# A change to a kernel

A Trainium2 kernel in raw Bass. Each change is traced through the code before it is run; then its result is given, and at the end why.

## The inputs

From the reference program:

~~~python
D_MODEL = 1024
BATCH = 1
SEQ = 256
DEPTH = 1
GRID_W = 64
CTX_LEN = 256
N_MOD = 6
NORM_EPS = 1e-6
MIX_WIDTH = D_MODEL
RET_HEADS = 4
RET_WIDTH = MIX_WIDTH // 2
RET_DV = RET_WIDTH // RET_HEADS
RET_DK = RET_DV // 2
RET_CHUNK = 128
DIFF_HEADS = 4
DIFF_WIDTH = MIX_WIDTH - RET_WIDTH
DIFF_DV = DIFF_WIDTH // DIFF_HEADS
DIFF_D = DIFF_DV // 2
Q_BLOCK = 128
ROPE_DIM = RET_DK
ROPE_BASE = 10000.0
RET_QK_COLS = RET_HEADS * RET_DK
IN_SPLITS = (RET_QK_COLS, 2 * RET_QK_COLS, 2 * RET_QK_COLS + RET_WIDTH, 2 * RET_QK_COLS + 2 * RET_WIDTH, 2 * RET_QK_COLS + 2 * RET_WIDTH + DIFF_WIDTH, 2 * RET_QK_COLS + 2 * RET_WIDTH + 2 * DIFF_WIDTH)
IN_COLS = 2 * RET_QK_COLS + 2 * RET_WIDTH + 3 * DIFF_WIDTH
PEER_HEADS = 8
PEER_NKEYS = 128
PEER_N_EXPERTS = PEER_NKEYS * PEER_NKEYS
PEER_QDIM = 256
PEER_HALF = PEER_QDIM // 2
PEER_TOPK = 16
PEER_BLOCK = 128
D_PLE = 256
D_MIX = 2 * D_MODEL
GM_WIDTH = D_MIX // 2
GM_HEADS = 8
GM_HEAD_DIM = GM_WIDTH // GM_HEADS
def setup_inputs(seed=0):
    out = dict(first_inputs(seed))
    for name, value in second_inputs(seed + 1).items():
        if name != "x":
            out[name + "_2"] = value
    return out
def setup_inputs(seed=0):
    import zlib
    import numpy as np
    out = dict(_drawn_inputs(seed))
    spreads = {}
    factors = {'norm1_g': 8.0,
     'norm2_g': 8.0,
     'ret_norm_g': 8.0,
     'diff_qk_norm_g': 8.0,
     'diff_lambda': 5.666,
     'diff_norm_g': 31.422,
     'peer_w_query': 3.233,
     'peer_sub_keys': 3.243,
     'peer_u': 3.617,
     'peer_v': 3.233,
     'gm_ln_g_2': 91.11,
     'gm_ln_b_2': 200.0,
     'conv_b_2': 29.878,
     'ple_norm_2': 200.0,
     'ple_b_gate_2': 200.0,
     'ffn1_norm_2': 8.0,
     'mix_norm_2': 4.573,
     'gm_b_s_2': 28.2,
     'gm_out_norm_2': 8.0,
     'dt_bias_2': 3.046,
     'a_log_2': 4.511,
     'd_skip_2': 52.971,
     'ssm_norm_2': 8.0,
     'ffn2_norm_2': 8.0,
     'p_2': 2.884,
     'ple_w_gate_2': 4.152,
     'ple_w_proj_2': 2.893}
    for name, (base, spread) in spreads.items():
        noise = np.random.default_rng([zlib.crc32(name.encode()), seed]).standard_normal(out[name].shape)
        drawn = base * np.exp(spread * noise) if base else spread * noise
        out[name] = __import__('jax').numpy.asarray(drawn.astype(out[name].dtype))
    for name, factor in factors.items():
        out[name] = (out[name] * factor).astype(out[name].dtype)
    return out
~~~

## The kernel

This version passes the check below. Parts that the changes do not touch are left out, as marked.

~~~python
from contextlib import ExitStack
import numpy as np
import concourse.bass as bass
from concourse import mybir
F32 = mybir.dt.float32
F32R = mybir.dt.float32r
BF16 = mybir.dt.bfloat16
U32 = mybir.dt.uint32
ALU = mybir.AluOpType
ACT = mybir.ActivationFunctionType
AXX = mybir.AxisListType.X
MUL, ADD, SUB, MAX, MIN, EQ = ALU.mult, ALU.add, ALU.subtract, ALU.max, ALU.min, ALU.is_equal
# ... lines 13 to 17 left out
HF = CH // 2
NH = 4
AHEAD = 3
# ... lines 21 to 29 left out
def offsets(spec):
    at, out = 0, {}
# ... lines 32 to 36 left out
ROFF, NROW = offsets(ROWS)
# ... lines 38 to 41 left out
    def wait_ge(self, sem, value):
        if self.passed.get(sem.name, 0) < value:
            self.passed[sem.name] = value
            self.e.wait_ge(sem, value)
# ... lines 46 to 48 left out
    def did(self, ins, sem=None):
        sem = self.own if sem is None else sem
        self.given[sem.name] = self.given.get(sem.name, 0) + 1
        self.prev = (sem, self.given[sem.name])
        return ins.then_inc(sem, 1)
def bc(ap, axis, n):
    a = ap.unsqueeze(axis)
# ... lines 56 to 63 stand in the diff
    j = h - (2 * NU - NG)
    return range(16 * j // NG, 16 * (j + 1) // NG) if j >= 0 else range(0)
PEER_U, PEER_V = {}, {}
def peer_order():
    order = [("u", c) for c in range(NU)]
# ... lines 69 to 72 left out
    return order
for _n, (_k, _c) in enumerate(peer_order()):
    (PEER_U if _k == "u" else PEER_V)[_c] = U_PEER + 2 * _n
def ffn_at(base, c):
# ... lines 77 to 168 stand in the diff
    while n < min(split + AHEAD + (u in ORD), len(SPLIT)):
        needed = range(u, 2 * (SPLIT[n] // 2 - NRAW) + 2)
        if any(w < U_OUT1 and HALVES[w][0] == "mod" for w in needed):
# ... lines 172 to 174 left out
REACH = [reach(u) if u <= U_OUT1 else min(ORD[u] + AHEAD + 1, len(SPLIT)) for u in range(U_END)]
def win_tables():
    evac, n = {}, 0
# ... lines 178 to 187 left out
    bank = win_bank(p, i)
    return max([WIN_EVAC[q, j] for q in range(p) for j in tiles_of(GROUPS[q]) if win_bank(q, j) == bank], default=0)
# ... lines 190 to 196 stand in the diff
def turned_at(j, i, k):
    return 16 * j + 8 * i + k + 1
# ... lines 199 to 205 stand in the diff
            return es.enter_context(nc.sbuf_tensor(name, [128, *shape], dt))
        def sem(name):
            return es.enter_context(nc.semaphore(name))
        PB = [es.enter_context(nc.psum_tensor(f"pb{i}", [128, 512], F32)) for i in range(8)]
# ... lines 210 to 212 left out
        HX = sb("HX", 2, 8, 256, dt=F32R)
        HC = sb("HC", 2, 8, 256, dt=F32R)
        cols = sb("cols", NCOL)
        rows = sb("rows", NROW)
        x = sb("x", 2, 1024)
        x_keep = nc.dram_tensor("x_keep", (128, 2048), F32).ap()
        modT = sb("modT", 48, 2)
        sm = sb("sm", 64)
        fsc = sb("fsc", 3, 256)
        AW = 26000
        ar = sb("ar", AW)
        def col(name):
            return cols[:, COFF[name][0]:COFF[name][1]]
# ... lines 226 to 228 left out
        class Arena:
            def __init__(self, at=0):
                self.at = at
            def get(self, *shape, dt=None):
                n = 1
                for s in shape:
                    n *= s
                v = ar[:, self.at:self.at + n]
                self.at += n
                assert self.at <= AW, self.at
                if dt is not None:
                    v = v.bitcast(dt)
                if len(shape) == 2:
                    v = v.rearrange("p (a b) -> p a b", a=shape[0])
                if len(shape) == 3:
# ... lines 244 to 250 stand in the diff
                                              sem("s_keys"))
        s_std = sem("s_std")
        s_tr, s_f, s_fh, s_fl = sem("s_tr"), sem("s_f"), sem("s_fh"), sem("s_fl")
        s_nd, s_nt, s_nf, s_nh, s_nl, s_eps = (sem("s_nd"), sem("s_nt"), sem("s_nf"), sem("s_nh"), sem("s_nl"),
                                               sem("s_eps"))
        s_t0 = sem("s_t0")
# ... lines 257 to 262 stand in the diff
            sem("s_win"), sem("s_wev"), sem("s_sqk"), sem("s_qn"), sem("s_qs"), sem("s_qk"), sem("s_rk"), sem("s_ht"),
# ... lines 264 to 290 left out
        def landed(u):
            n = u // 2
            return s_raw[n % NRAW], 16 * (n // NRAW + 1)
# ... lines 294 to 297 left out
        def used(u):
            return ORD[u] + 1
        def read(u):
# ... lines 301 to 307 stand in the diff
            pair = (w_hi[:, ORD[u] % NH, :], w_lo[:, ORD[u] % NH, :])
            return pair if pat is None else [p.rearrange(pat, **kw) for p in pair]
        a1 = Arena()
        ctx = a1.get(2, 1024)
# ... lines 312 to 314 left out
        msk = a1.get(4, 1024)
        kTd = a1.get(4, 512)
        PT = a1.get(2, 1024)
        yv = a1.get(2, 1024)
        dist = a1.get(4, 512)
# ... lines 320 to 327 left out
        crow_ctx, scr, junk = msk[:, 0, :], msk[:, 1, :], msk[:, 2, :]
# ... lines 329 to 336 left out
        rs = sm[:, 58:62]
        epsc = sm[:, 56:57]
        part, root_ = sb_[:, 0:2], sb_[:, 2:4]
# ... lines 340 to 346 stand in the diff
        s1, s2 = yv[:, 0, 0:512], yv[:, 1, 0:512]
        r8 = sa[:, 0:8]
        sqk = [PT[:, 0, 0:512], PT[:, 0, 512:1024]]
        dg4 = PT[:, 1, 0:512].rearrange("p (i t) -> p i t", i=4)
# ... lines 351 to 367 left out
        S = a5.get(16, 128)
# ... lines 369 to 471 left out
        def hl(k, i):
            return [HX[:, s_, k, i * 128:(i + 1) * 128] for s_ in range(2)]
        def cl(k, i):
            return [cat[k // 8][:, s_, k % 8, i * 128:(i + 1) * 128] for s_ in range(2)]
# ... lines 476 to 486 stand in the diff
            k = n - TB_U
            H_ = cat[k // 8]
            return H_[:, 0, k % 8, :], H_[:, 1, k % 8, :], col("catg")[:, k:k + 1], None
# ... lines 490 to 501 left out
        def bank_of(n):
            for first, banks in ((TB_Y, (4, 5, 6, 7)), (TB_U, (4, 5, 6, 7)), (TB_RET, (4, 5)),
                                 (TB_DIFF, (6, 7))):
                if n >= first:
# ... lines 506 to 523 stand in the diff
                    e.dma_start(skeep, keys_d).then_inc(s_keys, 16)
                if n == U_QUERY // 2 + 4:
                    e.wait_ge(s_res, result(N_PEER, 1, 1))
                    e.dma_start(x_keep, x[:, :, :].rearrange("p i d -> p (i d)")).then_inc(s_xkeep, 16)
# ... lines 528 to 533 stand in the diff
                e.dma_start(raw[:, n % NRAW, :], wall[n]).then_inc(s_raw[n % NRAW], 16)
            for i in range(2):
                for hf in range(2):
                    s_ = slice(hf * 512, (hf + 1) * 512)
                    e.wait_ge(s_fin, 2 * i + hf + 1)
                    e.dma_start(out_d[i * 128:(i + 1) * 128, s_], gt[:, i, s_]).then_inc(s_out, 16)
            e.wait_ge(s_out, 64)
        def tensor_program(e):
            t = Engine(e, s_used)
            def mm(o, l, r, start, stop):
                return e.matmul(o, l, r, start=start, stop=stop, skip_group_check=True)
# ... lines 545 to 548 left out
            def block(n, src, nt=2):
                b, old = bank_of(n)
                if old is not None:
                    t.wait_ge(s_fl, old + 1)
                for i in range(nt):
                    ins = e.transpose(PB[b][:, i * 128:(i + 1) * 128], src(i), ident)
                t.did(ins, s_tr)
            def mod_block(n):
                u = HALF_OF["mod", n]
# ... lines 558 to 583 stand in the diff
                    i0 = (i % 2) * 128
                    for kk in range(2):
                        k = 2 * hh + kk
                        ins = mm3(o, [src[:, s_, k, i0:i0 + 128] for s_ in range(2)], [v_[:, kk, c0:512] for v_ in wv],
# ... lines 588 to 592 left out
            def head_turn(bank, srcs):
                for j, s_ in enumerate(srcs):
                    ins = e.transpose(PB[bank][:, j * 128:(j + 1) * 128], s_, ident)
                t.did(ins, s_ht)
            for name, n, *more in FRONT:
# ... lines 598 to 616 stand in the diff
# ... lines 617 to 725 left out
            def row_of(first, ones, dg, banks):
                for k in range(8):
                    yield
                    t.wait_ge(s_dg, first + k + 1)
                    t.did(mm(PB[banks[k // 4]][:, (k % 4) * 128:(k % 4 + 1) * 128], ones, dg[:, k % 2, :], True, True),
                          s_row)
            def row1():
                t.wait_ge(s_ones, 1)
                t.wait_ge(s_fl, TB_RET)
# ... lines 735 to 970 left out
            def y_blocks():
                t.wait_ge(s_yn, 4)
                t.wait_ge(s_fl, TB_Y)
# ... lines 974 to 989 left out
        def scalar_program(e):
            a = Engine(e, s_a)
            made = 0
            def act(out, in_, func, scale=1.0, bias=None, acc=None, sig=None, free=False):
                if not free:
                    a.settle()
                kw = {} if bias is None else {"bias": bias}
# ... lines 997 to 1005 stand in the diff
                        a.wait_ge(s_used, made - NH + 1)
                    act(w_hi[:, made % NH, :], raw_half(w), ACT.Copy, sig=s_hi)
                    made += 1
            def high(n):
                hi, _, gain, shift = block_of(n)
                if shift is None:
# ... lines 1012 to 1018 stand in the diff
                act(t1, t1, ACT.Exp, scale=-1.0, sig=s_spa)
                a.wait_ge(s_sp, 2 * n + 2)
                act(t3, t2, ACT.Ln, sig=s_spa)
            def halves_squared(j, i, scr_):
                for hf in range(2):
                    a.wait_ge(s_res, result(j, i, hf))
                    act(scr_, x[:, i, hf * 512:(hf + 1) * 512], ACT.Square, scale=1.0 / 32,
                        acc=rs[:, 2 * i + hf:2 * i + hf + 1])
# ... lines 1027 to 1032 left out
            def highs(j, i, ks=range(8)):
                for k in ks:
                    if j == N_PEER:
                        if k % 2:
# ... lines 1037 to 1039 left out
                            act(scaled4[:, k % 4, :], norm_bank(j, i, k), ACT.Identity, scale=G2[:, k:k + 1],
                                bias=modT[:, 24 + k, 0:1])
# ... lines 1042 to 1065 left out
            a.wait_ge(s_cols, 16)
            act(c2, c2, ACT.Silu, sig=s_c2)
# ... lines 1068 to 1078 stand in the diff
                if name == "gammas":
# ... lines 1080 to 1092 stand in the diff
                    for i in tiles_of(g):
# ... lines 1094 to 1098 left out
                        src = PB[2][:, 256 * (i == 2):256 + 256 * (i == 2)] if narrow else PB[i][:, :]
# ... lines 1100 to 1119 left out
                elif name == "score":
# ... lines 1121 to 1123 left out
                    for p in range(2):
                        m_ = mx[:, 2 * r + p:2 * r + p + 1]
                        a.wait_ge(s_mx, 2 * n + p + 1)
                        act(E[r][p], PB[4 + p][:, :], ACT.Exp, scale=qpos[:, i, 2 * h + p:2 * h + p + 1], bias=m_,
                            acc=sums[:, 2 * r + p:2 * r + p + 1], sig=s_ex)
# ... lines 1129 to 1136 left out
                elif name == "mask":
                    lf, lb = lg[:, n:n + 1], lg[:, 4 + n:5 + n]
                    a.wait_ge(s_dist, 16)
                    a.wait_ge(s_mk, 2 * n + 1)
                    act(msk[:, n, 0:512], mtmp[0], ACT.Exp)
                    act(msk[:, n, 512:1024], dist[:, 2, :], ACT.Exp, scale=lf)
                    if n:
                        a.wait_ge(s_mk, 2 * n)
# ... lines 1145 to 1170 left out
            for c in range(8):
                for m in range(2):
                    ahead(U_QUERY + 2 * c + m)
                a.wait_ge(s_used, used(U_QUERY + 2 * c + 1))
# ... lines 1175 to 1227 left out
            def ffn(base, n0):
                def gate_up(c):
# ... lines 1230 to 1232 left out
                    a.wait_ge(s_used, used(at[0] + 1))
# ... lines 1234 to 1303 left out
            for gi, (dst, f) in enumerate([(m_v, ACT.Gelu), (m_v, ACT.Gelu), (m_u, ACT.Gelu), (m_u, ACT.Gelu),
# ... lines 1305 to 1310 left out
                a.wait_ge(s_used, used(U_IN2 + 4 * gi + 3))
# ... lines 1312 to 1351 left out
        def vector_program(e):
            v = Engine(e, s_v)
            made = 0
            def tt(out, a_, b_, op, sig=None, free=False):
                if not free:
                    v.settle()
                v.did(e.tensor_tensor(out, a_, b_, op), sig)
            def ts(out, a_, c0, c1=None, op0=MUL, op1=None, sig=None):
                v.settle()
                if op1 is None:
                    v.did(e.tensor_scalar(out, a_, c0, None, op0), sig)
                else:
                    v.did(e.tensor_scalar(out, a_, c0, c1, op0, op1), sig)
            def stt(out, a_, s_, b_, op0=MUL, op1=ADD, sig=None, free=False):
                if not free:
                    v.settle()
                v.did(e.scalar_tensor_tensor(out, a_, s_, b_, op0, op1), sig)
# ... lines 1369 to 1374 left out
            def rcp(out, a_, sig=None):
                v.settle()
                v.did(e.reciprocal(out, a_), sig)
            def ahead(u):
                nonlocal made
                while made < REACH[u]:
                    w = SPLIT[made]
                    if w not in LO_POOL:
                        v.wait_ge(s_hi, made + 1)
                        tt(w_lo[:, made % NH, :], raw_half(w), w_hi[:, made % NH, :].bitcast(F32), SUB, sig=s_lov)
                    made += 1
# ... lines 1386 to 1392 stand in the diff
                hi, lo, gain, shift = block_of(n)
                if shift is None:
                    stt(lo, block_bank(n), gain, hi.bitcast(F32), MUL, SUB, sig=s_fl, free=True)
                else:
                    tt(lo, fsc[:, n % 3, :], hi.bitcast(F32), SUB, sig=s_fl, free=True)
            def blocks(first, n):
                for k in range(n):
                    scaled(first + k)
                    if k:
                        low(first + k - 1)
                    yield
                low(first + n - 1)
            def turn(first, n):
                for _ in blocks(first, n):
                    pass
            def softplus(n, out, a_, t1, t2, t3, sign):
# ... lines 1409 to 1416 left out
                tt(t2, t2, out, ADD)
                rcp(t2, t2)
                tt(t3, t3, t2, MUL)
                tt(t3, t3, t1, MUL)
# ... lines 1421 to 1427 stand in the diff
                def difference(k):
# ... lines 1429 to 1444 left out
            def norm(j, last, add):
# ... lines 1446 to 1457 left out
                else:
# ... lines 1459 to 1461 left out
                    norm_lows(j, 0, range(4, 8))
# ... lines 1463 to 1480 stand in the diff
                red(r_, heads8(sqk[n % 2]))
                ts(r_, r_, 1.0 / 64, EPS, MUL, ADD, sig=s_qn)
                g_ = qkg[:, 0:64] if n < 2 else qkg[:, 64:128]
                tt(heads8(ap), heads8(ap), bc(g_, 1, 8), MUL)
# ... lines 1485 to 1491 left out
            def rope(ap, i, sig):
# ... lines 1493 to 1512 left out
            def maxima(n):
                i, h, r = n // 4, n % 4, n % 2
                for p in range(2):
# ... lines 1516 to 1518 left out
                    ts(m_, m_, qneg[:, i, 2 * h + p:2 * h + p + 1], sig=s_mx)
            def mean_squares(ysq, i, c0, at):
                y_ = yv[:, i, c0:c0 + 512]
# ... lines 1522 to 1537 stand in the diff
                    softplus(0, lg, row("logit"), sa[:, 0:8], sb_[:, 0:8], sc[:, 0:8], -1)
                    ts(lg, lg, -1.0, sig=s_lg)
# ... lines 1540 to 1544 left out
                    tt(lam, sa[:, 0:1], sa[:, 1:2], SUB)
# ... lines 1546 to 1563 stand in the diff
                    v.wait_ge(s_wev, group_done(3 if n < 2 else 4))
                    unit(n, pj(n, 1536, 2048) if n < 2 else pj(n - 2, 2048, 2560))
                elif name == "rope":
                    if n < 2:
                        rope(pj(n, 1536, 2048), n, s_qk)
                    elif n < 4:
                        rope(pj(n - 2, 2048, 2560), n - 2, s_qk)
                    else:
# ... lines 1572 to 1578 stand in the diff
                    maxima(n)
                elif name == "turn" and n == 7:
                    combine(7)
                elif name == "mask":
                    lf, lb = lg[:, n:n + 1], lg[:, 4 + n:5 + n]
                    v.wait_ge(s_dist, 16)
                    ts(mtmp[0], dist[:, 1, :], lb)
                    stt(mtmp[0], dist[:, 0, :], lf, mtmp[0], sig=s_mk)
                    v.wait_ge(s_mka, n + 1)
# ... lines 1588 to 1621 left out
            def row_of(first, colap, dst, dg, banks):
                for k in range(8):
                    if k >= 2 or first:
                        v.wait_ge(s_row, first + max(k - 1, 0))
                    ts(dg[:, k % 2, :], ident, colap(k), sig=s_dg)
                    yield
                v.wait_ge(s_row, first + 8)
# ... lines 1629 to 1638 left out
            steps = row_of(0, lambda k: modT[:, 16 + k, 0:1], gate, dg1, [6, 7])
            for k in range(1, 4):
# ... lines 1641 to 1650 stand in the diff
                    c_ = slice(8 * half_, 8 * half_ + 8)
                    v.settle()
                    for vals, idx, src in jobs:
# ... lines 1654 to 1786 left out
            def ffn(base, n0):
                def gate_up(c):
# ... lines 1789 to 1793 left out
                    v.wait_ge(s_used, used(at[1] + 1))
# ... lines 1795 to 1817 left out
            for c in range(6):
                for m in range(2):
                    ahead(U_XBC + 2 * c + m)
                v.wait_ge(s_used, used(U_XBC + 2 * c + 1))
# ... lines 1822 to 1948 left out
            for i in range(2):
                for g_ in range(2):
                    s_ = slice(g_ * 512, (g_ + 1) * 512)
# ... lines 1952 to 1958 left out
            def added(i):
# ... lines 1960 to 1968 left out
            def gates(i):
                for hf in range(2):
                    s_ = slice(hf * 512, (hf + 1) * 512)
                    tt(gt[:, i, s_], PB[GT_BANK[2 * i + hf]][:, :], big2[:, s_], ADD, sig=s_gt, free=True)
            def gated_rows(i):
                for hf in range(2):
                    s_ = slice(hf * 512, (hf + 1) * 512)
                    v.wait_ge(s_sg2, 2 * i + hf + 1)
# ... lines 1977 to 1983 stand in the diff
                    stt(gt[:, i, s_], x[:, i, s_], root_[:, i:i + 1], big2[:, 1024 + hf * 512:1536 + hf * 512], MUL, MUL,
                        sig=s_fin)
            v.wait_ge(s_t0, N_END + 1)
            gates(0)
            gated_rows(0)
            v.wait_ge(s_used, used(U_PLEG + 7))
# ... lines 1990 to 1993 left out
        def gpsimd_program(e):
            p = Engine(e, s_p)
            made = 0
            def ahead(u):
                nonlocal made
                while made < REACH[u]:
                    w = SPLIT[made]
                    if w in LO_POOL:
                        if w in (U_PEER + 7, U_PEER + 20):
                            p.wait_ge(*LOW[w - 1])
                        p.wait_ge(s_hi, made + 1)
                        p.settle()
                        p.did(e.tensor_tensor(w_lo[:, made % NH, :], raw_half(w),
                                              w_hi[:, made % NH, :].bitcast(F32), SUB), s_lop)
                    made += 1
# ... lines 2009 to 2016 left out
            e.dma_start(big[:, 0:2048], bigrows_d[0:2048].partition_broadcast(128)).then_inc(s_big, 16)
            e.dma_start(gw, gws_d.rearrange("p (h t) -> p h t", h=8)).then_inc(s_gw, 16)
# ... lines 2019 to 2025 left out
            e.dma_start(big2, bigrows_d[2048:4096].partition_broadcast(128)).then_inc(s_big, 16)
            e.dma_start(pT, pT_d.rearrange("p (k t) -> p k t", k=2)).then_inc(s_pt, 16)
# ... lines 2028 to 2043 left out
def kernel(**inputs):
# ... lines 2045 to 2058 left out
    wr = a["w_mod"][0].T.reshape(48, 128, HF)
# ... lines 2060 to 2075 left out
    wall = np.concatenate(chunks)
# ... lines 2077 to 2079 left out
    quarter = 16
# ... lines 2081 to 2107 left out
    dist = np.stack([np.maximum(d, 0), np.maximum(-d, 0), d + 256, 256 - d]).astype(f)
    dist = dist.reshape(4, 2, 128, 256).transpose(2, 0, 1, 3).reshape(128, 2048)
    pT = a["p_2"][0, 0].T.reshape(2, 128, 256).transpose(1, 0, 2).reshape(128, 512)
# ... lines 2111 to 2117 stand in the diff
    aps = [nc.dram_tensor(f"in_{k}", v.shape, F32, kind="ExternalInput").ap() for k, v in arrays.items()]
    out = nc.dram_tensor("out", (256, 1024), F32, kind="ExternalOutput").ap()
    program(nc, *aps, out, wall.shape[0])
    res = run(nc, [{f"in_{k}": v for k, v in arrays.items()}], core_ids=[0])
    return res.results[0]["out"].reshape(1, 256, 1024)
~~~

## The check

Each version is built for the chip and then run in the instruction-level simulator with its race detector on. The run must end, and the outputs must be finite and agree with the reference within bounds. A version can fail by a data race, a semaphore race, a deadlock, NaN or inf, wrong values, a read of memory that it has not written, or a refusal by the build. The simulator fills memory that was never written with NaN and refuses most reads of bytes that still belong to an earlier tile.

## Change 1, to the kernel above

~~~diff
--- before.py
+++ after.py
@@ -56,8 +56,8 @@
     shape = list(a.shape)
     shape[axis] = n
     return a.broadcast_to(shape)
-U_FRONT, U_OUT1, U_QUERY, U_PEER = 0, 72, 80, 96
-U_FFN1, U_XBC, U_IN2, U_OUT2, U_FFN2, U_PLEP, U_PLEG, U_END = 352, 418, 430, 454, 470, 536, 538, 546
+U_FRONT, U_OUT1, U_QUERY, U_PEER = 0, 40, 48, 64
+U_FFN1, U_XBC, U_IN2, U_OUT2, U_FFN2, U_PLEP, U_PLEG, U_END = 320, 386, 398, 422, 438, 504, 506, 514
 NU = 26
 NG = 22
 def blocks_after(h):
@@ -77,92 +77,108 @@
     gate = base if c == 0 else base + 4 + 6 * (c - 1)
     down = base + 8 + 6 * c if c < 10 else base + 64
     return gate, gate + 2, down
-LO_POOL = (set(range(84, 96 + 5)) | set(range(96 + 7, 96 + 12))
-           | set(range(96 + 20, 96 + 25))
-           | set(range(421, 457)))
+LO_POOL = (set(range(U_QUERY, U_PEER + 5)) | set(range(U_PEER + 7, U_PEER + 12))
+           | set(range(U_PEER + 20, U_PEER + 25))
+           | set(range(U_XBC + 3, U_OUT2 + 3)))
 GROUPS = [3, 4, 5, 0, 1, 2]
 def tiles_of(g):
     return [0, 1] if g in (2, 3) else [0, 1, 2, 3]
-MOD_PE = range(6)
-EARLY = [6, 0, 7, 1, 8, 9, 2, 10, 3, 11, 12, 4, 13, 5, 14, 15]
+MOD_PE = [8, 9, 10, 11, 12, 14]
+NMOD = 16
 def front_steps():
     steps = []
-    def mods(a, b):
-        steps.extend(("mod", n) for n in range(a, b))
+    def mods(*ns):
+        steps.extend(("mod", n) for n in ns)
     def win(p, h, *more):
         steps.append(("win", p, h))
         steps.extend(more)
-    for n in EARLY[:8]:
-        mods(n, n + 1)
-    steps.append(("diag", 0))
-    for n in EARLY[8:]:
-        mods(n, n + 1)
-    steps.extend([("xturn", 0), ("gain", 0)])
-    win(0, 0, ("cturn", 0))
-    win(0, 1, ("cturn", 1), ("cturn", 2), ("ctx", 0), ("ctx", 1))
-    win(0, 2, ("cturn", 3), ("ctx", 2), ("ctx", 3))
-    win(0, 3, ("evac", 0), ("ctx", 4), ("ctx", 5))
-    win(1, 0, ("ctx", 6), ("ctx", 7), ("square", 0))
-    mods(16, 18)
-    win(1, 1, ("square", 1), ("unit", 0))
-    mods(18, 19)
-    win(1, 2, ("rope", 0), ("unit", 1), ("gammas", 0))
-    mods(19, 20)
-    win(1, 3, ("evac", 1), ("rope", 1))
-    mods(20, 22)
+    mods(0, 8, 1, 9)
+    steps.extend([("diag", 0), ("xturn", 0)])
+    mods(2)
+    steps.extend([("diag", 1), ("cturn", 0), ("gain", 0), ("rows", 0)])
+    mods(10, 3, 11)
+    steps.extend([("xturn", 1), ("cturn", 1), ("gain", 1), ("rows", 1)])
+    win(0, 0)
+    mods(4, 12, 5, 13)
+    steps.extend([("xturn", 2), ("cturn", 2), ("gain", 2), ("rows", 2)])
+    win(0, 1)
+    mods(6, 14, 7, 15)
+    steps.extend([("xturn", 3), ("cturn", 3), ("gain", 3), ("rows", 3)])
+    win(0, 2)
+    win(0, 3, ("evac", 0))
+    mods(16, 17)
+    win(1, 0, ("square", 0), ("square", 1), ("unit", 0))
+    mods(18)
+    win(1, 1, ("rope", 0), ("unit", 1))
+    mods(19)
+    win(1, 2, ("rope", 1))
+    mods(20, 21)
+    win(1, 3, ("evac", 1), ("gammas", 0))
     win(2, 0, ("square", 2), ("square", 3), ("unit", 2), ("qturn", 0), ("qturn", 1))
-    mods(22, 23)
+    mods(22)
     win(2, 1, ("rope", 2), ("unit", 3), ("qturn", 2), ("qturn", 3))
-    mods(23, 24)
+    mods(23)
     win(2, 2, ("rope", 3), ("square", 4), ("unit", 4))
+    mods(24)
     win(2, 3, ("evac", 2), ("square", 5), ("unit", 5))
+    mods(25)
     win(3, 0, ("kturn", 0), ("kturn", 1))
-    mods(24, 26)
+    mods(26, 27)
     win(3, 1, ("kturn", 2), ("kturn", 3), ("score", 0))
-    mods(26, 27)
+    mods(28)
     win(3, 2, ("score", 1), ("turn", 0))
-    mods(27, 28)
+    mods(29)
     steps.extend([("score", 2), ("weigh", 0), ("turn", 1)])
     win(3, 3, ("evac", 3), ("score", 3), ("weigh", 1), ("turn", 2))
-    mods(28, 30)
+    mods(30, 31)
     steps.extend([("score", 4), ("weigh", 2), ("turn", 3)])
-    win(4, 0, ("score", 5), ("weigh", 3), ("turn", 4), ("mask", 0))
-    mods(30, 31)
+    win(4, 0, ("score", 5), ("weigh", 3), ("turn", 4))
+    mods(32, 33)
     win(4, 1, ("score", 6), ("weigh", 4), ("turn", 5), ("rope", 4))
-    mods(31, 32)
+    mods(34, 35)
     win(4, 2, ("score", 7), ("weigh", 5), ("turn", 6), ("rope", 5))
-    mods(32, 33)
-    win(4, 3, ("evac", 4), ("weigh", 6), ("turn", 7), ("mask", 1))
-    mods(33, 34)
-    win(5, 0, ("rturn", 0), ("weigh", 7), ("mask", 2))
-    win(5, 1, ("rturn", 1), ("mask", 3))
-    mods(34, 36)
-    win(5, 2, ("rscore", 0), ("dnorm", 0))
-    mods(36, 38)
+    mods(36, 37)
+    win(4, 3, ("evac", 4), ("weigh", 6), ("turn", 7))
+    mods(38, 39)
+    win(5, 0, ("rturn", 0), ("weigh", 7), ("mask", 0), ("mask", 1))
+    win(5, 1, ("rturn", 1), ("mask", 2))
+    win(5, 2, ("rscore", 0), ("mask", 3), ("dnorm", 0))
     win(5, 3, ("evac", 5), ("rscore", 1), ("rweigh", 0))
-    mods(38, 40)
-    steps.extend([("added", 1), ("rscore", 2), ("rweigh", 1)])
-    mods(40, 42)
-    steps.extend([("rscore", 3), ("rweigh", 2)])
-    mods(42, 43)
-    steps.extend([("rweigh", 3), ("dblocks", 0)])
-    mods(43, 48)
-    steps.extend([("rnorm", 0), ("added", 2)])
+    steps.extend([("rscore", 2), ("rweigh", 1), ("added", 1)])
+    steps.extend([("rscore", 3), ("rweigh", 2), ("rweigh", 3), ("dblocks", 0), ("rnorm", 0)])
     return steps
 FRONT = front_steps()
-def front_halves():
-    order = [s for s in FRONT if s[0] in ("mod", "win")]
-    first = [s for s in order if s[:2] == ("win", 0)]
-    rest = [s for s in order if s not in first]
-    at = rest.index(("mod", EARLY[12]))
-    return rest[:at] + first + rest[at:]
-HALVES = front_halves()
+HALVES = [s for s in FRONT if s[0] == "win" or (s[0] == "mod" and s[1] < NMOD)]
 assert len(HALVES) == U_OUT1
 HALF_OF = {s: u for u, s in enumerate(HALVES)}
 SPLIT = [u for u in range(U_END) if u >= U_OUT1 or HALVES[u][0] == "win"]
 ORD = {u: n for n, u in enumerate(SPLIT)}
-LO_POOL |= {HALF_OF["win", p, h] for p in (0, 3, 4, 5) for h in range(4)} | set(range(U_QUERY, U_QUERY + 4))
-MOD_V = [s[1] for s in HALVES if s[0] == "mod" and s[1] not in MOD_PE]
+LO_POOL |= {HALF_OF["win", p, h] for p in (0, 3, 4, 5) for h in range(4)}
+GATE2 = range(40, 48)
+MOD_V = [s[1] for s in FRONT if s[0] == "mod" and s[1] not in MOD_PE] + list(GATE2)
+def mod_slot(n):
+    return (n % 4, (n - NMOD) // 4) if n < GATE2[0] else (4 + n % 2, (n - GATE2[0]) // 2)
+def mod_issue():
+    at, u = {}, 0
+    for s in FRONT:
+        if s in HALF_OF:
+            u = HALF_OF[s]
+        elif s[0] == "mod" or s[0] == "mask":
+            at[s] = u
+    for n in GATE2:
+        at["mod", n] = U_OUT1 + (n - GATE2[0]) // 2
+    out, chunk = {}, 0
+    for n in range(NMOD, 48):
+        if n < NMOD + 4:
+            before = HALF_OF["win", 0, 2]
+        elif n in GATE2[:2]:
+            before = at["mask", 3]
+        else:
+            before = at["mod", n - (2 if n in GATE2 else 4)]
+        chunk = max(chunk, (before + 9) // 2)
+        out.setdefault(chunk, []).append(n)
+    return out
+MOD_ISSUE = mod_issue()
 def reach(u):
     split = sum(1 for w in SPLIT if w < u)
     n = split
@@ -190,7 +206,7 @@
 def group_done(g):
     p = GROUPS.index(g)
     return max(WIN_EVAC[p, i] for i in tiles_of(g))
-TB_X, TB_CTX, TB_DIFF, TB_RET, TB_U, TB_Y = 0, 8, 16, 20, 24, 32
+TB_DIFF, TB_RET, TB_U, TB_Y = 16, 20, 24, 32
 N_PEER, N_F1, N_MIX, N_F2, N_PLE, N_END = range(6)
 def result(j, i, half):
     return 4 * j + 2 * i + half + 1
@@ -199,7 +215,7 @@
 def bank_turned(j, i, k):
     return turned_at(j, i, k if i else 7 if j == N_PEER else k // 4 * 4 + 3)
 CTX_AT = {0: -256, 1: 256 - 512, 4: 768 - 2048, 5: 1280 - 2560}
-def program(nc, wall, keys_d, cols_d, rows_d, bigrows_d, crow_d, dist_d, x_d, ctx_d, pT_d, gws_d, out_d, n_chunks):
+def program(nc, wall, keys_d, cols_d, rows_d, bigrows_d, crow_d, wmod_d, dist_d, x_d, ctx_d, pT_d, gws_d, out_d, n_chunks):
     assert n_chunks * 2 == U_END
     with ExitStack() as es:
         def sb(name, *shape, dt=F32):
@@ -244,7 +260,7 @@
                     v = v.rearrange("p (a b c) -> p a b c", a=shape[0], b=shape[1])
                 return v
         s_v, s_a, s_p = sem("s_v"), sem("s_a"), sem("s_p")
-        s_rows, s_cols, s_x, s_dist = sem("s_rows"), sem("s_cols"), sem("s_x"), sem("s_dist")
+        s_rows, s_cols, s_x, s_ctx, s_dist = sem("s_rows"), sem("s_cols"), sem("s_x"), sem("s_ctx"), sem("s_dist")
         s_big, s_gw, s_pt, s_out = sem("s_big"), sem("s_gw"), sem("s_pt"), sem("s_out")
         s_raw = [sem(f"s_raw{i}") for i in range(NRAW)]
         s_hi, s_lov, s_lop, s_used, s_keys = (sem("s_hi"), sem("s_lov"), sem("s_lop"), sem("s_used"),
@@ -257,6 +273,7 @@
         s_xkeep, s_xback = sem("s_xkeep"), sem("s_xback")
         s_res = sem("s_res")
         s_sp, s_spa, s_lg, s_lam, s_lama = sem("s_sp"), sem("s_spa"), sem("s_lg"), sem("s_lam"), sem("s_lama")
+        s_rawm = [sem(f"s_rawm{i}") for i in range(6)]
         s_crow, s_c2, s_modu, s_modv, s_mod = sem("s_crow"), sem("s_c2"), sem("s_modu"), sem("s_modv"), sem("s_mod")
         s_mk, s_mka = sem("s_mk"), sem("s_mka")
         s_win, s_wev, s_sqk, s_qn, s_qs, s_qk, s_rk, s_ht, s_heads = (
@@ -301,7 +318,9 @@
             if u in ORD:
                 return LOW[u]
             n = HALVES[u][1]
-            return (s_modu, MOD_PE.index(n) + 1) if n in MOD_PE else (s_modv, MOD_V.index(n) + 1)
+            return (s_modu, MOD_PE.index(n) + 1) if n in MOD_PE else summed(n)
+        def summed(n):
+            return s_modv, MOD_V.index(n) + 1
         def raw_half(u):
             return raw[:, (u // 2) % NRAW, (u % 2) * HF:(u % 2 + 1) * HF]
         def parts(u, pat=None, **kw):
@@ -340,7 +359,8 @@
         dgn = fsc[:, 2, :].rearrange("p (i t) -> p i t", i=2)
         c2 = col("c2")
         c2v = c2.rearrange("p (k j) -> p k j", j=2)
-        pm = PB[3][:, 0:96].rearrange("p (n j) -> p n j", j=2)
+        pm = [PB[6 + b][:, 0:12].rearrange("p (n j) -> p n j", j=2) for b in range(2)]
+        mod_raw = [msk[:, h, :] for h in range(4)] + [dist[:, 2 * h:2 * h + 2, :].rearrange("p a b -> p (a b)") for h in range(2)]
         G1 = sc[:, 0:16].rearrange("p (k j) -> p k j", j=2)
         G2 = sa[:, 0:8]
         qkg = row("qkg")
@@ -476,11 +496,10 @@
         def y_block(i, k):
             return yv[:, i, k * 128:(k + 1) * 128]
         def block_of(n):
-            if n < TB_CTX:
-                return HX[:, 0, n, :], HX[:, 1, n, :], G1[:, n, 0:1], modT[:, n, 0:1]
             if n < TB_DIFF:
-                k = n - TB_CTX
-                return HC[:, 0, k, :], HC[:, 1, k, :], G1[:, k, 1:2], modT[:, k, 1:2]
+                k, j = n // 4 * 2 + n % 2, n % 4 // 2
+                H_ = HC if j else HX
+                return H_[:, 0, k, :], H_[:, 1, k, :], G1[:, k, j:j + 1], modT[:, k, j:j + 1]
             if n < TB_U:
                 k = n - TB_RET if n >= TB_RET else 4 + n - TB_DIFF
                 return HC[:, 0, k, :], HC[:, 1, k, :], mg[:, k:k + 1], None
@@ -506,18 +525,20 @@
                     return banks[(n - first) % len(banks)], n - len(banks) if n - first >= len(banks) else None
         def block_bank(n):
             if n < TB_DIFF:
-                return PB[4 + n % 8 // 2][:, n % 2 * 256:n % 2 * 256 + 256]
+                return PB[4 + n % 4 // 2][:, n % 2 * 256:n % 2 * 256 + 256]
             return PB[bank_of(n)[0]][:, 0:256]
         def sync_program(e):
             e.dma_start(cols[:, :], cols_d).then_inc(s_cols, 16)
             e.dma_start(crow_ctx, crow_d[1024:2048].partition_broadcast(128)).then_inc(s_crow, 16)
             e.dma_start(crow, crow_d[0:1024].partition_broadcast(128)).then_inc(s_crow, 16)
             for n in range(n_chunks):
+                if n == 1:
+                    e.dma_start(x[:, :, :], x_d.rearrange("(i p) d -> p i d", p=128)).then_inc(s_x, 16)
                 if n == 2:
+                    e.dma_start(ctx, ctx_d.rearrange("(i p) d -> p i d", p=128)).then_inc(s_ctx, 16)
+                if n == 6:
                     e.dma_start(rows[:, :], rows_d.partition_broadcast(128)).then_inc(s_rows, 16)
-                    e.dma_start(x[:, :, :], x_d.rearrange("(i p) d -> p i d", p=128)).then_inc(s_x, 16)
-                    e.dma_start(ctx, ctx_d.rearrange("(i p) d -> p i d", p=128)).then_inc(s_x, 16)
-                if n == 14:
+                if n == 10:
                     e.dma_start(dist, dist_d.rearrange("p (a b) -> p a b", a=4)).then_inc(s_dist, 16)
                 if n == U_QUERY // 2:
                     e.wait_ge(s_pt_, 8)
@@ -528,6 +549,17 @@
                 if n == PEER_V[44] // 2:
                     e.wait_ge(s_w, 24)
                     e.dma_start(x[:, :, :].rearrange("p i d -> p (i d)"), x_keep).then_inc(s_xback, 16)
+                for m in MOD_ISSUE.get(n, []):
+                    place, times = mod_slot(m)
+                    if m < NMOD + 4:
+                        e.wait_ge(*summed(15))
+                        e.wait_ge(s_std, 2)
+                    elif m in GATE2[:2]:
+                        e.wait_ge(s_mk, 8)
+                        e.wait_ge(s_mka, 4)
+                    else:
+                        e.wait_ge(*summed(m - (2 if m in GATE2 else 4)))
+                    e.dma_start(mod_raw[place], wmod_d[m - NMOD]).then_inc(s_rawm[place], 16)
                 if n >= NRAW:
                     for u in (2 * (n - NRAW), 2 * (n - NRAW) + 1):
                         e.wait_ge(*read(u))
@@ -558,26 +590,28 @@
                 w = raw_half(u).rearrange("p (k n) -> p k n", k=8)
                 t.wait_ge(*landed(u))
                 t.wait_ge(s_c2, 1)
+                quarter, q = n % 8 // 2, MOD_PE.index(n)
+                if quarter >= 2:
+                    t.wait_ge(s_mod, quarter - 1)
                 for k in range(8):
-                    ins = mm(pm[:, n, :], w[:, k, :], c2v[:, k, :], k == 0, k == 7)
+                    ins = mm(pm[quarter % 2][:, q, :], w[:, k, :], c2v[:, k, :], k == 0, k == 7)
                 t.did(ins, s_modu)
-            def first_turn(n, src, dg):
-                for i in range(2):
-                    ins = mm(block_bank(n)[:, i * 128:(i + 1) * 128], src[:, i, n % 8 * 128:(n % 8 + 1) * 128],
-                             dg4[:, dg + i, :], True, True)
-                t.did(ins, s_tr)
+            def first_turn(h, src, j):
+                for k in (2 * h, 2 * h + 1):
+                    for i in range(2):
+                        ins = mm(block_bank(4 * h + 2 * j + k % 2)[:, i * 128:(i + 1) * 128], src[:, i, k * 128:(k + 1) * 128],
+                                 dg4[:, 2 * j + i, :], True, True)
+                    t.did(ins, s_tr)
             def projection(p, hh):
                 g, u = GROUPS[p], HALF_OF["win", p, hh]
                 wv = parts(u, "p (k n) -> p k n", k=2)
                 t.wait_ge(*LOW[u])
-                t.wait_ge(s_fl, TB_X + 2 * hh + 2)
+                t.wait_ge(s_fl, 4 * hh + 2)
                 for i in tiles_of(g):
                     if hh == 0 and win_free(p, i):
                         t.wait_ge(s_wev, win_free(p, i))
-                    if hh == 0 and i == 3 and p == 0:
-                        t.wait_ge(s_mod, 1)
                     if i >= 2:
-                        t.wait_ge(s_fl, TB_CTX + 2 * hh + 2)
+                        t.wait_ge(s_fl, 4 * hh + 4)
                     c0 = 256 if (g == 0 and i >= 2) else 0
                     o = PB[win_bank(p, i)][:, 256 * (i == 2):256 + 256 * (i == 2)] if c0 else PB[i][:, :]
                     src = HX if i < 2 else HC
@@ -598,19 +632,21 @@
                 if name == "mod" and n in MOD_PE:
                     mod_block(n)
                 elif name == "xturn":
-                    t.wait_ge(s_x, 32)
+                    t.wait_ge(s_x, 16)
                     t.wait_ge(s_nd, 2)
-                    for k in range(8):
-                        first_turn(TB_X + k, x, 0)
+                    if n:
+                        t.wait_ge(s_f, 2 * n)
+                    first_turn(n, x, 0)
                 elif name == "cturn":
+                    t.wait_ge(s_ctx, 16)
                     t.wait_ge(s_nd, 4)
-                    t.wait_ge(s_f, 2 * n + 2)
-                    for k in (2 * n, 2 * n + 1):
-                        first_turn(TB_CTX + k, ctx, 2)
+                    if n:
+                        t.wait_ge(s_fh, 4 * n)
+                    first_turn(n, ctx, 1)
                 elif name == "win":
                     projection(n, more[0])
                 elif name == "qturn":
-                    t.wait_ge(s_f, 16)
+                    t.wait_ge(s_fl, 16)
                     t.wait_ge(s_qk, 2)
                     if n >= 2:
                         t.wait_ge(s_heads, n - 1)
@@ -997,9 +1033,9 @@
                 if acc is not None:
                     kw["accum_out"] = acc
                 a.did(e.activation(out, in_, func, scale=scale, **kw), sig)
-            def ahead(u):
+            def ahead(u, only=False):
                 nonlocal made
-                while made < REACH[u]:
+                while made < (ORD[u] + 1 if only else REACH[u]):
                     w = SPLIT[made]
                     a.wait_ge(*landed(w))
                     if made >= NH:
@@ -1012,7 +1048,13 @@
                     a.wait_ge(s_tr, n + 1)
                     act(hi, block_bank(n), ACT.Copy, scale=gain, sig=s_fh)
                 else:
-                    a.wait_ge(s_f, n + 1)
+                    if n % 4 < 2:
+                        a.wait_ge(s_f, n // 4 * 2 + n % 4 + 1)
+                    else:
+                        a.wait_ge(s_tr, n // 4 * 4 + 4)
+                        if n >= 3:
+                            a.wait_ge(s_fl, n - 2)
+                        act(fsc[:, n % 3, :], block_bank(n), ACT.Identity, scale=gain, bias=shift)
                     act(hi, fsc[:, n % 3, :], ACT.Copy, sig=s_fh)
             def softplus_parts(n, t1, t2, t3):
                 a.wait_ge(s_sp, 2 * n + 1)
@@ -1068,11 +1110,12 @@
             a.wait_ge(s_crow, 32)
             for r in (crow_ctx, crow):
                 act(r, r, ACT.Silu, sig=s_c2)
-            a.wait_ge(s_x, 32)
-            for i, s in enumerate([x[:, 0, :], x[:, 1, :], ctx[:, 0, :], ctx[:, 1, :]]):
-                act(scr, s, ACT.Square, scale=1.0 / 32, acc=rs[:, i:i + 1])
             a.wait_ge(s_eps, 1)
-            act(rs, rs, ACT.Sqrt, bias=epsc, sig=s_std)
+            for j, (src, here) in enumerate(((x, s_x), (ctx, s_ctx))):
+                a.wait_ge(here, 16)
+                for i in range(2):
+                    act(scr, src[:, i, :], ACT.Square, scale=1.0 / 32, acc=rs[:, 2 * j + i:2 * j + i + 1])
+                act(rs[:, 2 * j:2 * j + 2], rs[:, 2 * j:2 * j + 2], ACT.Sqrt, bias=epsc, sig=s_std)
             def qk_rows(n):
                 return pj(n, 1536, 2048) if n < 2 else pj(n - 2, 2048, 2560)
             for name, n, *more in FRONT:
@@ -1080,13 +1123,12 @@
                     softplus_parts(0, sa[:, 0:8], sb_[:, 0:8], sc[:, 0:8])
                     a.wait_ge(s_lam, 1)
                     act(sa[:, 0:2], sa[:, 0:2], ACT.Exp, sig=s_lama)
-                elif name == "gain":
-                    ahead(HALF_OF["win", 0, 0])
-                    for k in range(8):
-                        high(TB_X + k)
-                elif name == "ctx":
-                    high(TB_CTX + n)
-                elif name == "win" or (name == "mod" and n >= 16):
+                elif name == "rows":
+                    for b in range(4 * n, 4 * n + 4):
+                        high(b)
+                        if b % 4 == 1:
+                            ahead(HALF_OF["win", 0, n], only=True)
+                elif name == "win":
                     ahead(HALF_OF[(name, n, *more)])
                 elif name == "evac":
                     g, u = GROUPS[n], HALF_OF["win", n, 3]
@@ -1386,7 +1428,7 @@
             def scaled(n):
                 _, _, gain, shift = block_of(n)
                 if shift is not None:
-                    v.wait_ge(s_tr, n // 2 * 2 + 2)
+                    v.wait_ge(s_tr, n // 4 * 4 + 2)
                     ts(fsc[:, n % 3, :], block_bank(n), gain, shift, MUL, ADD, sig=s_f)
             def low(n):
                 v.wait_ge(s_fh, n + 1)
@@ -1421,7 +1463,7 @@
                 ts(t1, a_, float(sign), 0.0, MUL, MAX)
                 tt(out, t1, t3, ADD)
             def inverse(j, i):
-                v.wait_ge(s_std, 1 + 2 * j + i + 1)
+                v.wait_ge(s_std, 2 + 2 * j + i + 1)
                 rcp(root_[:, i:i + 1], root_[:, i:i + 1])
                 ts(dgn[:, i, :], ident, root_[:, i:i + 1], sig=s_nd)
             def norm_lows(j, i, ks):
@@ -1463,18 +1505,30 @@
                     inverse(j, 1)
                 norm_lows(j, 1, range(8))
             def mod_block(n):
-                u = HALF_OF["mod", n]
-                w = raw_half(u)
-                v.wait_ge(*landed(u))
-                if n < 16:
+                if n >= NMOD:
+                    place, times = mod_slot(n)
+                    w = mod_raw[place]
+                    v.wait_ge(s_rawm[place], 16 * times + 16)
+                else:
+                    u = HALF_OF["mod", n]
+                    w = raw_half(u)
+                    v.wait_ge(*landed(u))
                     v.wait_ge(s_c2, 2)
                     v.did(e.scalar_tensor_tensor(junk, w, 1.0, crow_ctx, MUL, MUL, accum_out=modT[:, n, 1:2]))
                     v.wait_ge(s_c2, 3)
                 v.settle()
                 v.did(e.scalar_tensor_tensor(w, w, 1.0, crow, MUL, MUL, accum_out=modT[:, n, 0:1]), s_modv)
-            def added_mods(a_, b, n):
-                bias = col("bmod")[:, a_:b]
-                tt(modT[:, a_:b, 0:n], modT[:, a_:b, 0:n], bc(bias, 2, n), ADD)
+            def added_mods(a_, b):
+                tt(modT[:, a_:b, 0], modT[:, a_:b, 0], col("bmod")[:, a_:b], ADD)
+            def gains(h):
+                for n in (2 * h, 2 * h + 1, 2 * h + 8, 2 * h + 9):
+                    src = modT[:, n, :]
+                    if n in MOD_PE:
+                        v.wait_ge(s_modu, MOD_PE.index(n) + 1)
+                        src = pm[h % 2][:, MOD_PE.index(n), :]
+                    ts(modT[:, n, :], src, col("bmod")[:, n:n + 1], op0=ADD, sig=s_mod if n == 2 * h + 9 else None)
+                s_ = slice(2 * h, 2 * h + 2)
+                stt(G1[:, s_, :], modT[:, 2 * h + 8:2 * h + 10, :], 1.0, bc(col("n1")[:, s_], 2, 2), ADD, MUL)
             def unit(n, ap):
                 r_ = r8s[:, n, :]
                 v.wait_ge(s_sqk, n + 1)
@@ -1522,16 +1576,13 @@
                 tt(ysq[:, i, :], y_, y_, MUL)
                 red(r16[:, at:at + 4], heads4(ysq[:, i, :]))
             v.wait_ge(s_cols, 16)
-            ctx_blocks = blocks(TB_CTX, 8)
             for name, n, *more in FRONT:
                 if name == "mod" and n not in MOD_PE:
-                    if n >= 16:
-                        ahead(HALF_OF[name, n])
                     mod_block(n)
                 elif name == "diag":
-                    v.wait_ge(s_std, 1)
-                    rcp(rs, rs)
-                    for i in range(4):
+                    v.wait_ge(s_std, n + 1)
+                    rcp(rs[:, 2 * n:2 * n + 2], rs[:, 2 * n:2 * n + 2])
+                    for i in (2 * n, 2 * n + 1):
                         ts(dg4[:, i, :], ident, rs[:, i:i + 1], sig=s_nd)
                 elif name == "gammas":
                     v.wait_ge(s_rows, 16)
@@ -1546,18 +1597,12 @@
                     ts(lam, lam, LAM_INIT, op0=ADD)
                     ts(mg[:, 4:8], mg[:, 4:8], 1.0 - LAM_INIT)
                 elif name == "gain":
-                    ahead(HALF_OF["win", 0, 0])
-                    added_mods(len(MOD_PE), 16, 2)
-                    v.wait_ge(s_modu, len(MOD_PE))
-                    tt(modT[:, 0:6, :], pm[:, 0:6, :], bc(col("bmod")[:, 0:6], 2, 2), ADD, sig=s_mod)
-                    for j in range(2):
-                        ts(G1[:, :, j], modT[:, 8:16, j], 1.0, op0=ADD)
-                        tt(G1[:, :, j], G1[:, :, j], col("n1"), MUL)
-                    turn(TB_X, 8)
-                elif name == "ctx":
-                    next(ctx_blocks)
-                    if n == 7:
-                        next(ctx_blocks, None)
+                    gains(n)
+                elif name == "rows":
+                    scaled(4 * n)
+                    scaled(4 * n + 1)
+                    for b in range(4 * n, 4 * n + 4):
+                        low(b)
                 elif name == "win":
                     ahead(HALF_OF[(name, n, *more)])
                 elif name == "unit":
@@ -1572,7 +1617,7 @@
                         v.wait_ge(s_wev, group_done(0))
                         rope(pj(n - 4, 0, 512), n - 4, s_rk)
                 elif name == "added":
-                    added_mods(*((16, 40) if n == 1 else (40, 48)), 1)
+                    added_mods(NMOD, GATE2[0])
                 elif name == "score":
                     if n:
                         combine(n - 1)
@@ -1641,10 +1686,15 @@
                 ahead(U_OUT1 + k)
                 for _ in range(2):
                     next(steps, None)
+                mod_block(GATE2[2 * k - 2])
+                mod_block(GATE2[2 * k - 1])
             turn(TB_RET, 4)
             ahead(U_OUT1 + 4)
             for _ in steps:
                 pass
+            mod_block(GATE2[6])
+            mod_block(GATE2[7])
+            added_mods(GATE2[0], 48)
             norm(N_PEER, U_OUT1 + 7, lambda i: gated(i, gate, yo1))
             def top16(jobs):
                 for half_ in range(2):
@@ -1977,7 +2027,7 @@
                     tt(gt[:, i, s_], gt[:, i, s_], prs[:, s_] if i else PB[4 + hf][:, :], MUL, free=True)
                     tt(x[:, i, s_], x[:, i, s_], gt[:, i, s_], ADD, sig=s_res)
             def scaled_rows(i):
-                v.wait_ge(s_std, 1 + 2 * N_END + i + 1)
+                v.wait_ge(s_std, 2 + 2 * N_END + i + 1)
                 rcp(root_[:, i:i + 1], root_[:, i:i + 1])
                 for hf in range(2):
                     s_ = slice(hf * 512, (hf + 1) * 512)
@@ -2111,7 +2161,7 @@
     gws = a["gm_w_s_2"][0].transpose(2, 0, 1).reshape(128, 1024)
     keys = a["peer_sub_keys"][0].transpose(3, 0, 1, 2).reshape(128, CH)
     arrays = {"wall": wall, "keys": keys, "cols": cols_h, "rows": rows_h, "bigrows": big_h, "crow": np.concatenate([a["c"][0], a["c_ctx"]]),
-              "dist": dist,
+              "wmod": wr[NMOD:], "dist": dist,
               "x": a["x"][0], "ctx": a["ctx"][0], "pT": pT, "gws": gws}
     arrays = {k: np.ascontiguousarray(v) for k, v in arrays.items()}
     nc = bacc.Bacc("TRN2", target_bir_lowering=False, num_devices=1)
~~~

### Trace

1. Hunks in order.
- `U_*` constants drop by 32; `LO_POOL` is rewritten relative to them.
- `MOD_PE`=[8,9,10,11,12,14], `NMOD`=16; new `FRONT`; `HALVES` keeps mods below 16; `MOD_V` is redefined; `mod_slot`, `MOD_ISSUE` are new.
- `TB_X` and `TB_CTX` go; new input `wmod_d`, semaphores `s_ctx` and `s_rawm[0..5]`, helper `summed`.
- `pm` moves to PB[6], PB[7]; `mod_raw` lies on `msk[:,0..3]` and `dist`.
- `block_of`, `block_bank`: block n<16 is x (PB4) or ctx (PB5).
- Sync: x, rows and dist loads move, the ctx load now signals `s_ctx`; `wmod` loads are added.
- Tensor: `mod_block`, `first_turn`, `projection`, xturn, cturn and qturn waits.
- Scalar: `ahead(only)`, `high`, split `s_std`, "rows".
- Vector: `scaled`, `inverse`, `mod_block`, `gains`, diag, rows, added, GATE2 blocks, `scaled_rows`.
- Host: `"wmod": wr[NMOD:]`.

2. Counts. `HALVES` is 16 mods plus 24 wins, 40 = `U_OUT1`. The order is mods 0,8,1,9,2,10,3,11 (u 0–7), win00 (8), mods 4,12,5,13 (9–12), win01 (13), mods 6,14,7,15 (14–17), win02 (18), win03 (19), win10 (20) up to win53 (39). `U_END`=514 needs 257 chunks. The host lines building `chunks` are left out. `s_std` now gets two front increments, and `inverse` and `scaled_rows` add one to match.

3. Issue table. Mods 16–19: `before`=18, chunk 13. `at`: 16,17→19; 18→20; 19→21; 20,21→22; 22→24; 23→25; 24→26; 25→27; 26,27→28; 28→29; 29→30; 30,31→31; 32,33→32; 34,35→33. Chunks: 20–22→14; 23–25→15; 26→16; 27,28→17; 29–31→18; 32→19; 33–35→20; 36–39→21. Mask 3 is at 38, so 40,41→23; 42,43→24; 44,45→(41+9)//2=25; 46,47→25.
Does a sync wait block a chunk its producer needs? Chunk 13 waits `summed(15)`; mod 15 is u 17, chunk 8, already issued. For mods 20–41 with `before`=b, vector runs `ahead(b)`, reaching at most b+3 (`split+AHEAD+1`, exclusive), chunk (b+3)//2, below (b+9)//2.

4. Slot reuse on `msk`. Mod m≥20 overwrites place m%4 after `summed(m-4)`, the `s_modv` increment on the in-place stt that last touches it. Mods 16–19 overwrite `crow_ctx`, `scr`, `junk`. `summed(15)` is `s_modv`≥10 (`MOD_V` begins 0,1,2,3,4,5,13,6,7,15). The last `junk` and `crow_ctx` stt precedes `v.settle()`, so that count covers it. `s_std`≥2 covers `scr`, since the Sqrt settles on the Squares. Reader wait: mod 16 takes `s_rawm[0]`≥16, mod 20 ≥32, mod 39 place 3 ≥96. One DMA is in flight per semaphore, and each new issue follows the earlier wait through `summed`.

5. Masks written over `msk`. Scalar: `act(msk[:, n, 0:512], …)` after `s_mk`≥2n+1. Vector signals `s_mk` after mods 36–39, which precede mask 0 in `FRONT`, and each `ts` or `stt` settles on the previous instruction. The last DMAs into places 0–3 were waited on by vector before that. Ordered through `s_mk`.

6. GATE2 on `dist`. Mods 40,41 wait `s_mk`≥8 and `s_mka`≥4. Scalar reads `dist[:, 2, :]` in mask n. Vector's second `s_mk` increment per mask follows `wait_ge(s_mka, n+1)`; where `s_mka` is incremented is left out. A pair 2n+1, 2n+2 per mask gives 8 after mask 3. Vector consumes 40–45 in `for k in range(1, 4)`, after `ahead(U_OUT1+k)`. For k=2, `ahead(42)` reaches w 45 (chunk 22), and mods 42,43 issue at chunk 24 after `summed(40)` and `summed(41)` from k=1. To reach chunk 24 sync passes `read(u)` waits for chunks 23−NRAW and below; NRAW is left out. For k=3, `ahead(43)` needs w 46, chunk 23, issued after mod 41. Mods 44–47 sit at chunk 25 and wait on 42–45; 46 waits `summed(44)`, which of the chunk-25 loads needs only mod 44's. No cycle appears.

7. `pm` banks. Quarter is n%8//2: 8,9→0 (PB6); 10,11→1 (PB7); 12→2 (PB6); 14→3 (PB7). Each group has its own columns q and finishes before the next `start`, which the Trainium skill's PSUM page says clears bits, not data. PE order: 8, 9, xturn0, cturn0, 10, 11, xturn1, cturn1, win00, 12. `gains(0)` waits `s_modu`≥1, then reads PB6 for n=8 while mod 9 may still be writing PB6? The loop is 0,1,8,9, with the wait at n=8 being ≥1 only. Vector order is mod0, mod1, diag0, mod2, diag1, gain0. Mod 9 precedes xturn0 on PE, but vector waits on no PE signal after mod 9 before `ts(modT[:, 8, :], pm[0][:, 0, :], …)`. Besides its own settles and `s_modu`≥1, vector's waits so far are `landed`, `s_c2`, `s_std`, `s_cols`.

8. Can DMA waits supply the order? Mod 2 is u 4, chunk 2. `landed(4)` implies a `read` wait only if 2≥NRAW, and then only on chunk 0 (mods 0, 8) for NRAW=2. Mod 9 is in chunk 1, whose `read` gates chunk 1+NRAW. Nothing before gain0 on vector waits on chunk 3 or later. `s_std`≥2 comes from scalar after `s_ctx`, issued at n=2, ahead of any such wait. So the PE write of PB6 columns 2:4 (mod 9) and the vector read of PB6 columns 0:2 are unordered. Both span 128 partitions. The Trainium skill's PSUM page states that two engines in one bank and quadrant collide even on disjoint columns. The passing code waited `s_modu`≥`len(MOD_PE)` before its single read of `pm`.

9. The same pattern for h=1: the read of n=10 waits `s_modu`≥3, with mod 11 writing PB7. Before gain1, vector ran mod 3 (chunk 3) and rows0, whose waits `s_tr`≥2 and `s_fh` cover cturn0 at most, which precedes mod 10. Unordered again. For h=2 and h=3 only one PE mod writes the bank, and `s_mod`≥quarter−1 follows the last read of `gains(0)` or `gains(1)`. In time mods 9 and 11 probably finish well before vector arrives, so a collision is schedule-dependent; the missing order is not.

10. PB4 and PB5. `s_tr` counts 4h+2 after xturn h and 4h+4 after cturn h. Vector `scaled` waits 4h+2, reads PB4, signals `s_f` 2h+1, 2h+2. xturn n waits `s_f`≥2n, but `low` reads `fsc`, not PSUM, so PB4 is free. Scalar alone reads PB5 after `s_tr`≥4h+4; cturn n waits `s_fh`≥4n. Closed.

11. `fsc` slots n%3. Block 2 uses slot 2, first use. Block 3 uses slot 0 and waits `s_fl`≥1, low(0). Block 4 (slot 1) is written by vector after low(1) and low(3); block 5 (slot 2) follows low(2), both behind `v.settle()`. Block 6 waits `s_fl`≥4, low(3), slot 0. Correct. Scalar reads `G1` and `modT` for ctx blocks after `s_f`, which vector signals after `gains`. `s_f` now totals 8 instead of 16, and qturn moves to `s_fl`≥16.

12. Later users. qturn needs PB6 reads done: `s_fl`≥16 follows `gains(3)`. `projection` waits `s_fl` 4hh+2 and 4hh+4, matching x and ctx blocks. The dropped `s_mod` wait guarded PB3, which no longer holds `pm`. `rows` lands at chunk 6; vector's `unit` 0 reads `qkg`, a `rows` view, at win10, while the printed vector `wait_ge(s_rows, 16)` sits in "gammas", now at win13. In the passing order unit 0 (win11) also preceded gammas (win12).

13. Weighing. Counts, slots and issue order close. The fault shown by printed lines is steps 7–9: vector reads PB6 after `s_modu`≥1 while nothing orders mod 9's matmuls into the same bank, repeated on PB7. It is met early, at gain0. The columns are disjoint and the matmuls likely end first, so a pass remains possible if only overlap in time or bytes is flagged. The forecast is a PSUM bank race.

Verdict before the run: it fails with a data race (chance of passing: 42 in 100).

### Result

The version failed with a data race.

~~~text
PsumBankConflict: PSUM bank conflict (core 0): DVE READ(pb6) and the earlier PE WRITE(pb6) both use PSUM bank 6, partitions 0-31, and nothing orders them: the earlier instruction is PE instruction #16 and engine DVE is only synchronized with PE instructions through #8.
Prior Instruction I-929 :  PE Matmult out=[dt.float32@pb6_set+2:[[512, 128], [1, 2]]] in=[dt.float32@cols_set+14:[[1100, 128], [1, 2]], dt.float32@raw_set+3968:[[6144, 128], [1, 128]]] start_tensor_calc=False stop_tensor_calc=True tile_size=(128, 128) tile_position=(0, 0)  update:S[s_modu]++1
Current Instruction I-18090 : DVE TensorScalarPtr wait:S[s_v]>=7 out=[dt.float32@modT_set+16:[[96, 128], [1, 2]]] in=[dt.float32@pb6_set:[[512, 128], [1, 2]], dt.float32@cols_set+24:[[1100, 128], [1, 1]]] op0=AluOpType.add reverse0=False op1=AluOpType.bypass reverse1=False apply_transpose=False is_tensor_scalar_addr=False is_scalar_tensor_tensor=False is_tensor_tensor_scan=False negate_second_output=False  update:S[s_v]++1
~~~

## Trying a fix

Step 7 found it: in `gains(0)` the `s_modu` wait is for 1, so the DVE read of `pb6` is synchronized with PE only through #8, mod 8's last matmul, while #16, mod 9's last, writes `pb6_set+2`. Step 9 names PB7's repeat.

~~~diff
--- before.py
+++ after.py
@@ -1525,5 +1525,5 @@
                     src = modT[:, n, :]
                     if n in MOD_PE:
-                        v.wait_ge(s_modu, MOD_PE.index(n) + 1)
+                        v.wait_ge(s_modu, max(q + 1 for q, m in enumerate(MOD_PE) if m % 8 // 2 == h))
                         src = pm[h % 2][:, MOD_PE.index(n), :]
                     ts(modT[:, n, :], src, col("bmod")[:, n:n + 1], op0=ADD, sig=s_mod if n == 2 * h + 9 else None)
~~~

The waits become 2, 4, 5 and 6, so each read of a `pm` bank follows every matmul group of its quarter; `s_mod` already orders the bank's reuse. Mods 9 and 11 stand on PE before the turns of their quarter and need nothing from that `gains`, so no cycle arises. The main risk is a second fault hidden so far, in the `msk` and `dist` slots or in left-out lines. Chance of passing: 66 in 100.

The patched version passed the check.

The run confirms that the waits of 2, 4, 5 and 6 leave nothing that the check flags, here or in the slots that the forecast feared; it was not made on a chip. The patch cures the fault by real order. It gives up only the overlap of the bank's first read with its second matmul group; for `gains(2)` and `gains(3)` the counts stay the same. A wait placed before the loop would serve too.

## Why change 1 failed

The deciding rule is on the Trainium skill's PSUM page: two engines on one bank and quadrant must be ordered even at disjoint columns. Before the change, `v.wait_ge(s_modu, len(MOD_PE))` stood ahead of the single read of `pm`. On a chip, an overlap in time would raise `PSUM_COLLISION` and could corrupt the read, by the same page; whether the two overlap there is not run.

The trace in hindsight. Steps 7 and 8 decided it, naming the exact pair. Step 13's doubt is settled: disjoint columns with no order are flagged. The PB[7] fault of step 9 is removed in the patched version (wait 4); its failure is not run.

The chunk table of step 3, "32→19; 33–35→20; 36–39→21", is false. Mod 33 has `before`=30, so (30+9)//2=19, and mods 36 and 37 have `before`=32, so (32+9)//2=20. The table should read 32,33→19; 34–37→20; 38,39→21. The error does not touch the fault. Step 3's bound "at most b+3" stands: b=19 (split 3, bound 7) reaches at most `SPLIT[6]`=22. Step 10 stands: "`low` reads `fsc`, not PSUM" holds for n<16, which is the case used. Steps 2, 6 and 8 rested on left-out lines (`chunks`, `s_mka`, `NRAW`).

To carry over. When several matmul groups share one PSUM bank at different columns and another engine reads one group's result, check that its wait covers every unordered matmul into that bank and quadrant, not only the group whose columns it reads.
